# A change to a kernel

A Trainium2 kernel in Tile for eight cores. Each change is traced through the code before it is run; then its result is given, and at the end why.

## The inputs

From the reference program:

~~~python
D_MODEL = 1024
BATCH = 1
SEQ = 1024
DEPTH = 1
GRID_W = 64
HEAD_DIM = 64
NA_HEADS = 4
NA_ROWS_MAX = 8
NA_COLS = 16
SWA_Q_HEADS = 8
SWA_KV_HEADS = 2
SWA_WINDOW = 128
SWA_BLOCK = 128
POOL_WINDOWS = (2, 4, 8, 16)
POOL_GROUP_DIM = 64
D_A = NA_HEADS * HEAD_DIM
D_B = SWA_Q_HEADS * HEAD_DIM
D_BKV = SWA_KV_HEADS * HEAD_DIM
D_C = len(POOL_WINDOWS) * POOL_GROUP_DIM
D_MIX = D_A + D_B + D_C
D_IN = 3 * D_A + D_B + 2 * D_BKV + D_C
N_GROUPS = 4
EXPERTS_PER_GROUP = 8
N_EXPERTS = N_GROUPS * EXPERTS_PER_GROUP
TOP_K_INNER = 2
D_EXPERT = 256
RMS_EPS = 1e-6
kernel_name = 'hybrid_natten_swa_pool_hmoe_encoder'
_drawn_inputs = setup_float32
def setup_float32(seed: int = 0) -> dict:
    key = jax.random.key(0)
    ks = jax.random.split(key, 17)
    n = jax.random.normal
    f32 = jnp.float32
    return {
        'x': n(ks[0], (BATCH, SEQ, D_MODEL), f32),
        'norm1_g': 1.0 + 0.05 * n(ks[1], (DEPTH, D_MODEL), f32),
        'w_in': n(ks[2], (DEPTH, D_MODEL, D_IN), f32) * D_MODEL ** -0.5,
        'nat_bias': 0.2 * n(ks[3], (DEPTH, NA_HEADS, 2 * NA_ROWS_MAX - 1, 2 * NA_COLS - 1), f32),
        'swa_sink': n(ks[4], (DEPTH, SWA_Q_HEADS), f32),
        'pool_w': n(ks[5], (DEPTH, len(POOL_WINDOWS), POOL_GROUP_DIM, POOL_GROUP_DIM), f32) * POOL_GROUP_DIM ** -0.5,
        'pool_scale': 1.0 + 0.1 * n(ks[6], (DEPTH, D_C), f32),
        'w_out': n(ks[7], (DEPTH, D_MIX, D_MODEL), f32) * D_MIX ** -0.5,
        'norm2_g': 1.0 + 0.05 * n(ks[8], (DEPTH, D_MODEL), f32),
        'router_g_w': n(ks[9], (DEPTH, D_MODEL, N_GROUPS), f32) * D_MODEL ** -0.5,
        'router_g_b': 0.01 * n(ks[10], (DEPTH, N_GROUPS), f32),
        'router_e_w': n(ks[11], (DEPTH, D_MODEL, N_EXPERTS), f32) * D_MODEL ** -0.5,
        'router_e_b': 0.01 * n(ks[12], (DEPTH, N_EXPERTS), f32),
        'expert_w_gate': n(ks[13], (DEPTH, N_EXPERTS, D_MODEL, D_EXPERT), f32) * D_MODEL ** -0.5,
        'expert_w_up': n(ks[14], (DEPTH, N_EXPERTS, D_MODEL, D_EXPERT), f32) * D_MODEL ** -0.5,
        'expert_w_down': n(ks[15], (DEPTH, N_EXPERTS, D_EXPERT, D_MODEL), f32) * D_EXPERT ** -0.5,
        'final_g': 1.0 + 0.05 * n(ks[16], (D_MODEL,), f32),
    }
def setup_float32(seed=0):
    import zlib
    import numpy as np
    out = dict(_drawn_inputs(seed))
    spreads = {}
    factors = {'swa_sink': 2.83, 'router_g_b': 3.567, 'router_e_b': 5.039}
    for name, (base, spread) in spreads.items():
        noise = np.random.default_rng([zlib.crc32(name.encode()), seed]).standard_normal(out[name].shape)
        drawn = base * np.exp(spread * noise) if base else spread * noise
        out[name] = __import__('jax').numpy.asarray(drawn.astype(out[name].dtype))
    for name, factor in factors.items():
        out[name] = (out[name] * factor).astype(out[name].dtype)
    return out
def setup_inputs():
    return {k: jnp.asarray(v).astype(jnp.bfloat16) for k, v in setup_float32(0).items()}
~~~

## The kernel

This version passes the check below. Parts that the changes do not touch are left out, as marked.

~~~python
import contextlib
import numpy as np
import concourse.bass as bass
from concourse import mybir
from concourse.libnrt import PhysicalAddress, get_dma_mask_from_physical, logical_to_physical_core_id
F32 = mybir.dt.float32
BF = mybir.dt.bfloat16
U32 = mybir.dt.uint32
ALU = mybir.AluOpType
ACT = mybir.ActivationFunctionType
AX = mybir.AxisListType
NEG = -1.0e30
C = 22
H2 = C // 2
PIECES = (0, 16, 44, 72, 100, 128)
G8 = [list(range(8))]
def input_shard_spec():
    return {}
def _bf16(a):
    import ml_dtypes
    return np.ascontiguousarray(a.astype(ml_dtypes.bfloat16))
def _tables():
    absd = np.full((8, 128, 384), 1.0e30, np.float32)
    nam = np.full((8, 2, 64, 74), NEG, np.float32)
    pa = np.zeros((8, 128, 4, 128), np.float32)
    pe = np.zeros((8, 128, 4, 128), np.float32)
    cs = np.clip(np.arange(64) - 8, 0, 48)
    for c in range(8):
        bs = min(max(c - 1, 0), 5)
        bn = min(max(c - 2, 0), 3)
        q = c * 128 + np.arange(128)[:, None]
        k = bs * 128 + np.arange(384)[None, :]
        d = np.abs(k - q)
        absd[c] = np.where(d <= 128, d, 1.0e30)
        for col in range(64):
            nam[c, :, col, cs[col] : cs[col] + 16] = 0.0
        for i in range(2):
            rs = min(max(2 * c + i - 4, 0), 8)
            for y in range(10):
                if rs <= 2 * bn + y < rs + 8:
                    nam[c, i, :, 64 + y] = 0.0
        for g, w in enumerate((2, 4, 8, 16)):
            for t in range(128):
                T = c * 128 + t
                lo, hi = max(T - w // 2, 0), min(T + w // 2, 1024)
                inv = 1.0 / (hi - lo)
                for s in range(lo, hi):
                    if c * 128 <= s < c * 128 + 128:
                        pa[c, s - c * 128, g, t] += inv
                    else:
                        o = s % 128
                        pe[c, 16 * (s // 128) + (o if o < 8 else o - 112), g, t] += inv
                pa[c, t, g, t] -= 1.0
    return absd, nam.reshape(8, 128, 74), pa.reshape(8, 128, 512), np.concatenate([pe[..., 0:8], pe[..., 120:128]], axis=3).reshape(8, 128, 64)
def kernel(tc, ins, outs):
    nc = tc.nc
    V, S, P, T, Y = nc.vector, nc.scalar, nc.gpsimd, nc.tensor, nc.sync
    x, out = ins["x"][0], outs[0][0]
    absd_h, nam_h, pa_h, pe_h = _tables()
    absd_d = nc.inline_tensor(_bf16(absd_h), name="absd")
    nam_d = nc.inline_tensor(_bf16(nam_h), name="nam")
    pa_d = nc.inline_tensor(_bf16(np.concatenate([pa_h, pe_h], axis=2)), name="pa")
    eye = np.eye(128, dtype=np.float32)
    edge = np.concatenate([eye[:, 0:8], eye[:, 120:128]], axis=1)
    tri_d = nc.inline_tensor(_bf16(np.concatenate([np.triu(np.ones((128, 128), np.float32)), edge], axis=1)), name="tri")
    cst = np.concatenate([eye, np.tile(np.arange(1, C + 1, dtype=np.float32), (128, 1)), np.tile(np.arange(8, dtype=np.float32), (128, 1))], axis=1)
    cst_d = nc.inline_tensor(np.ascontiguousarray(cst), name="cst")
    scr = nc.dram_tensor("biasrows", [4, 21, 64], BF)
    w_in, w_out = ins["w_in"][0], ins["w_out"][0]
    eg, eu, ed = ins["expert_w_gate"][0], ins["expert_w_up"][0], ins["expert_w_down"][0]
    with (
        tc.sbuf_pool(name="cp", bufs=1) as cp,
        tc.sbuf_pool(name="wk", bufs=2) as wk,
        tc.psum_pool(name="ps", bufs=1) as ps,
    ):
        def pA(shape, dt=F32, name="pA"):
            return ps.tile(shape, dt, name=name, tag="A", bufs=4)
        def pT(shape, dt=F32, name="pT"):
            return ps.tile(shape, dt, name=name, tag="T", bufs=2)
        def pO(shape, dt=F32, name="pO"):
            return ps.tile(shape, dt, name=name, tag="O", bufs=2)
        def sb(shape, dt, name, tag=None):
            return cp.tile(shape, dt, name=name, tag=tag or name)
        def wload(q, t, c0, n, lo=0, hi=8):
            return q.dma_start(
                out=t[:, lo:hi], in_=w_in[128 * lo : 128 * hi, c0 : c0 + n].rearrange("(c p) n -> p c n", p=128)
            )
        def after(dma, earlier, kind=mybir.DependencyClass.Sync):
            tc.add_manual_dep(dma.ins, earlier.ins.name, mybir.DependencyInfo(kind, mybir.DependencyReason.DATA))
        with tc.manual_schedule():
            def awake(n, tile):
                for i in range(n):
                    T.matmul(tile, lhsT=zero[:, 0:128], rhs=zero[:, 0 : tile.shape[-1]], start=True, stop=True)
            kvb = sb([128, 256], BF, "kvb")
            kva = sb([128, 512], BF, "kva_own")
            ksw = sb([128, 3, 256], BF, "ksw")
            kna = sb([128, 5, 512], BF, "kna")
            ue_all = sb([128, 256], BF, "ue_all")
            oT = sb([128, 8, 128], BF, "oT")
            P.memset(kna[:].rearrange("p a b -> p (a b)").bitcast(F32), 0.0)
            exchange = contextlib.ExitStack()
            with tc.sbuf_pool(name="none", bufs=1):
                cc = exchange.enter_context(tc.collective(replica_groups=G8, shared_outs=[ksw[:], kna[:], ue_all[:]], sems=3))
                NOSYNC = mybir.DependencyClass.NoSync
                wkvb = sb([128, 8, 256], BF, "wkvb")
                wkva = sb([128, 2, 8, 256], BF, "wkva")
                wqb = sb([128, 2, 8, 256], BF, "wqb")
                wqa = sb([128, 8, 256], BF, "wqa")
                wcu = sb([128, 8, 256], BF, "wcu")
                xo = sb([128, 1024], BF, "xo")
                cstt = sb([128, 128 + C + 8], F32, "cstt")
                idf = cstt[:, 0:128]
                iotaC = cstt[:, 128 : 128 + C]
                iota8 = cstt[:, 128 + C : 128 + C + 8]
                S.dma_start(out=cstt[:], in_=cst_d[:, :])
                grow = sb([18, 128], BF, "grow")
                S.dma_start(out=grow[0:8], in_=ins["norm1_g"][0].rearrange("(c p) -> c p", p=128))
                wload(S, wkvb, 1280, 256, 0, 4)
                warm = sb([128, 1], F32, "warm")
                V.memset(warm[:], 0.0)
                S.activation(out=warm[:], in_=warm[:], func=ACT.Exp)
                pid = Y.partition_id()
                Y.dma_start(out=xo[:], in_=x[bass.ds(pid * 128, 128), :])
                wload(Y, wkvb, 1280, 256, 4, 8)
                absd = sb([128, 384], BF, "absd")
                Y.dma_start(out=absd[:], in_=absd_d[bass.ds(pid, 1)].rearrange("o p f -> p (o f)"))
                wload(Y, wqb[:, 0], 768, 256)
                nb = sb([4, 15, 31], BF, "nb")
                S.dma_start(out=nb[:], in_=ins["nat_bias"][0])
                sink = sb([128, 8], BF, "sink")
                S.dma_start(out=sink[:], in_=bass.AP(ins["swa_sink"][0:1, :].tensor, 0, [[0, 128], [1, 8]]))
                namt = sb([128, 74], BF, "namt")
                Y.dma_start(out=namt[:], in_=nam_d[bass.ds(pid, 1)].rearrange("o p f -> p (o f)"))
                wload(Y, wkva[:, 0], 256, 256)
                wload(Y, wkva[:, 1], 512, 256, 0, 4)
                zero = sb([128, 512], BF, "zero")
                V.memset(zero[:], 0.0)
                nhalf = sb([128, 1], F32, "nhalf")
                P.memset(nhalf[:], -0.5)
                onesf = sb([128, 128], F32, "onesf")
                P.memset(onesf[:], 1.0)
                onesb = sb([128, 1], BF, "onesb")
                P.memset(onesb[:], 1.0)
                l8 = sb([128, 8], F32, "l8")
                V.memset(l8[:], NEG)
                pb = sb([4, 21, 64], BF, "pb")
                P.memset(pb[:], 0.0)
                qs = sb([128, 8, 128], BF, "qs")
                qn = sb([128, 4, 128], BF, "qn")
                V.memset(qs[:], 0.0)
                P.memset(qn[:], 0.0)
                idb = sb([128, 128], BF, "idb")
                V.tensor_copy(out=idb[:], in_=idf)
                wup = pO([128, 512], name="wup")
                for i in range(7):
                    T.matmul(wup[:], lhsT=zero[:, 0:128], rhs=zero[:], start=True, stop=True)
                gtp1 = pT([128, 8], BF, "gtp1")
                T.transpose(gtp1[:], grow[0:8], idb[0:8, 0:8])
                g1f = sb([128, 8], F32, "g1f")
                V.tensor_copy(out=g1f[:], in_=gtp1[:])
                def rstd_of(ss, name):
                    m = sb([128, 1], F32, name + "m")
                    if ss.shape[-1] == 1:
                        P.tensor_scalar(out=m[:], in0=ss[:], scalar1=1e-6, scalar2=None, op0=ALU.add)
                    elif ss.shape[-1] == 2:
                        P.tensor_scalar(out=m[:], in0=ss[:, 0:1], scalar1=ss[:, 1:2], scalar2=1e-6, op0=ALU.add, op1=ALU.add)
                    else:
                        P.tensor_scalar(out=ss[:, 3:4], in0=ss[:, 0:1], scalar1=ss[:, 1:2], scalar2=1e-6, op0=ALU.add, op1=ALU.add)
                        P.tensor_tensor(out=m[:], in0=ss[:, 2:3], in1=ss[:, 3:4], op=ALU.add)
                    r = sb([128, 1], F32, name)
                    P.tensor_tensor(out=r[:], in0=m[:], in1=nhalf[:], op=ALU.pow)
                    return r
# ... lines 173 to 178 left out
                for hh in range(2):
                    xtp = pT([128, 4, 128], BF, "xtp")
                    for k in range(4):
                        T.transpose(xtp[:, k], xo[:, 512 * hh + 128 * k : 512 * hh + 128 * k + 128], idb[:])
                    V.tensor_tensor(out=hT[:, 4 * hh : 4 * hh + 4], in0=xtp[:], in1=g1f[:, 4 * hh : 4 * hh + 4].unsqueeze(2).broadcast_to([128, 4, 128]), op=ALU.mult)
                    S.copy(out=xTr[:, 4 * hh : 4 * hh + 4], in_=xtp[:])
                diag = sb([128, 128], F32, "diag")
                V.tensor_scalar(out=diag[:], in0=idf, scalar1=rs1[:], scalar2=None, op0=ALU.mult)
                V.tensor_copy(out=pb[:, 3:18, 17:48], in_=nb[:, :, ::-1])
                Y.dma_start(out=scr[:, :, :], in_=pb[:])
# ... lines 189 to 191 left out
                rbp = pA([128, 128], F32, "rbp")
                T.matmul(rbp[:], lhsT=onesf[:], rhs=diag[:], start=True, stop=True)
                vpb = pA([128, 128], name="vpb")
                for k in range(8):
                    T.matmul(vpb[:], lhsT=hT[:, k], rhs=wkvb[:, k, 128:256], start=k == 0, stop=k == 7)
                rb = sb([128, 128], F32, "rb")
                V.tensor_copy(out=rb[:], in_=rbp[:])
                kvb_k = V.tensor_tensor(out=kvb[:, 0:128], in0=kpb[:], in1=rb[:], op=ALU.mult)
                kvb_v = S.activation(out=kvb[:, 128:256], in_=vpb[:], func=ACT.Copy, scale=rs1[:])
                def neighbours(window, own, first, needs, sem):
                    for arm in tc.SwitchCoreId([mybir.EngineType.Pool], n=128):
# ... lines 203 to 205 left out
                        for r in sorted(range(8), key=lambda r: abs(r - rank)):
# ... lines 207 to 211 left out
                            if r in needs(rank):
                                total += bin(get_dma_mask_from_physical(phys[r], phys[rank])).count("1")
                        cc.wait_inc(sem, total, acquire=[window[:]])
                def first_s(r):
                    return min(max(r - 1, 0), 5)
                def first_n(r):
                    return min(max(r - 2, 0), 3)
                def needs_s(r):
                    return range(first_s(r), first_s(r) + 3)
                def needs_n(r):
                    top = [min(max(row - 4, 0), 8) for row in (2 * r, 2 * r + 1)]
                    return range(top[0] // 2, (top[1] + 7) // 2 + 1)
                vpid = V.partition_id()
                V.tensor_copy(out=ksw[:, bass.ds((vpid >= 1) + (vpid >= 7), 1)], in_=kvb[:].unsqueeze(1))
                neighbours(ksw, kvb, first_s, needs_s, cc.sems[0])
                wv_1 = wload(Y, wkva[:, 1], 512, 256, 4, 8)
# ... lines 228 to 230 left out
                nam = sb([128, 10, 64], BF, "nam")
                P.tensor_tensor(out=nam[:], in0=namt[:, 0:64].unsqueeze(1).broadcast_to([128, 10, 64]), in1=namt[:, 64:74].unsqueeze(2).broadcast_to([128, 10, 64]), op=ALU.add)
                namf = nam[:].rearrange("p a b -> p (a b)")
                nsink = sb([128, 8], F32, "nsink")
                V.tensor_scalar(out=nsink[:], in0=sink[:], scalar1=-1.0, scalar2=None, op0=ALU.mult)
                bias_s = sb([128, 8, 384], BF, "bias_s")
                def swa_bias(heads):
                    for h in heads:
                        if h < 4:
                            V.tensor_scalar(out=bias_s[:, h], in0=absd[:], scalar1=-(2.0 ** -(h + 1)), scalar2=None, op0=ALU.mult)
                        else:
                            S.mul(bias_s[:, h], absd[:], -(2.0 ** -(h + 1)))
                sinkf = sb([128, 8], F32, "sinkf")
                def swa_q(kvh):
                    qp = pA([128, 2, 128], name="qp")
                    for m in range(2):
                        for k in range(8):
                            T.matmul(qp[:, m], lhsT=wqb[:, kvh, k, 128 * m : 128 * m + 128], rhs=hT[:, k], start=k == 0, stop=k == 7)
                    for half in range(2):
                        o = qs[64 * kvh : 64 * kvh + 64, 4 * kvh : 4 * kvh + 4].rearrange("p (m t) f -> p t m f", t=2)[:, half]
                        V.scalar_tensor_tensor(out=o, in0=qp[64 * half : 64 * half + 64], scalar=0.125, in1=rb[64 * half : 64 * half + 64].unsqueeze(1).broadcast_to([64, 2, 128]), op0=ALU.mult, op1=ALU.mult)
                evac = []
                def natten_k():
                    kpa = pO([128, 2, 128], name="kpa")
                    for m in range(2):
                        for k in range(8):
                            T.matmul(kpa[:, m], lhsT=wkva[:, 0, k, 128 * m : 128 * m + 128], rhs=hT[:, k], start=k == 0, stop=k == 7)
                    return kpa
                def natten_v():
                    vpa = pO([128, 256], name="vpa")
                    for k in range(8):
                        T.matmul(vpa[:], lhsT=hT[:, k], rhs=wkva[:, 1, k], start=k == 0, stop=k == 7)
                    return vpa
                def natten_send(vpa):
                    evac.append(S.activation(out=kva[:, 256:512], in_=vpa[:], func=ACT.Copy, scale=rs1[:]))
                    wload(Y, wqa, 0, 256)
                def natten_exchange():
                    V.tensor_copy(out=kna[:, bass.ds((vpid >= 1) + (vpid >= 2) + (vpid >= 6) + (vpid >= 7), 1)], in_=kva[:].unsqueeze(1))
                    neighbours(kna, kva, first_n, needs_n, cc.sems[1])
                    d0 = 9 - ((pid >= 1) + (pid >= 2) + (pid >= 6) + (pid >= 7)) * 2
                    for h in (0, 2):
                        for i in range(2):
                            base = scr[h, bass.ds(d0 - i, 12), :]
                            src = bass.AP(base.tensor, base.offset + 33, [[1, 64], [21 * 64, 2], [1, 640]])
                            third = Y.dma_start(out=btr[64 * i : 64 * i + 64, h : h + 2], in_=src)
                            for e in evac:
# ... lines 277 to 279 left out
                def natten_q():
                    qpa = pA([128, 2, 128], name="qpa")
                    for m in range(2):
                        for k in range(8):
                            T.matmul(qpa[:, m], lhsT=wqa[:, k, 128 * m : 128 * m + 128], rhs=hT[:, k], start=k == 0, stop=k == 7)
                    for half in range(2):
                        r = slice(64 * half, 64 * half + 64)
                        o = qn[r].rearrange("p (m t) f -> p t m f", t=2)[:, half]
                        V.scalar_tensor_tensor(out=o, in0=qpa[r], scalar=0.125, in1=rb[r].unsqueeze(1).broadcast_to([64, 2, 128]), op0=ALU.mult, op1=ALU.mult)
                btr = sb([128, 4, 640], BF, "btr")
                later = []
                fourth = []
                def late(out_, in_):
                    later.append(Y.dma_start(out=out_, in_=in_))
# ... lines 294 to 306 left out
                def w_out_load(hh):
                    late(wo[:, 2 * hh : 2 * hh + 2], w_out[256 * hh : 256 * hh + 256].rearrange("(c p) n -> p c n", p=128))
                def loads():
# ... lines 310 to 312 left out
                    late(grow[16:18], ins["pool_scale"][0].rearrange("(c p) -> c p", p=128))
                    late(pat[:], pa_d[bass.ds(pid, 1)].rearrange("o p f -> p (o f)"))
                    late(pw[:], ins["pool_w"][0].rearrange("g a b -> a g b"))
                    n = len(later)
# ... lines 317 to 319 left out
                    late(wr[:, :, 4:36], ins["router_e_w"][0].rearrange("(c p) n -> p c n", p=128))
                    late(rb_[:, 0:4], bass.AP(ins["router_g_b"][0:1, :].tensor, 0, [[0, 128], [1, 4]]))
                    late(rb_[:, 4:36], bass.AP(ins["router_e_b"][0:1, :].tensor, 0, [[0, 128], [1, 32]]))
                    late(g2b[:], bass.AP(ins["norm2_g"][0:1, :].tensor, 0, [[0, 128], [1, 1024]]))
                    big = [later[n + 1], later[n + 2]]
                    for hh in (3,):
# ... lines 326 to 328 left out
                    def gate(e):
                        late(wg[e][:], eg[bass.ds(pid + 8 * e, 1)].rearrange("o (c p) n -> p (o c) n", p=128))
                        late(wu[e][:], eu[bass.ds(pid + 8 * e, 1)].rearrange("o (c p) n -> p (o c) n", p=128))
                    def down(e):
                        late(wd[e][:], ed[bass.ds(pid + 8 * e, 1)].rearrange("o (c p) n -> p (o c) n", p=128))
                    gate(0)
                    gate(1)
# ... lines 336 to 343 left out
                    down(3)
                    late(gf[:], bass.AP(ins["final_g"][:].tensor, 0, [[0, 128], [1, 1024]]))
                    for i in range(2, len(big)):
                        after(big[i], big[i - 2])
# ... lines 348 to 353 left out
                def pool_u():
                    up = pO([128, 256], name="up")
                    for k in range(8):
                        T.matmul(up[:], lhsT=hT[:, k], rhs=wcu[:, k], start=k == 0, stop=k == 7)
                    S.activation(out=uo[:], in_=up[:], func=ACT.Copy, scale=rs1[:])
                def pool_edges():
                    uep = pO([16, 256], name="uep")
                    T.matmul(uep[:], lhsT=tri[:, 128:144], rhs=uo[:], start=True, stop=True)
                    ue_ready = S.copy(out=ue[:], in_=uep[:])
                    after(fourth[0], ue_ready)
                    inc = cc.remote_dma_broadcast_einops(ue_all[:], ue[:], remote_sem=cc.sems[2], repeat="R p f -> S (R p) f")
                    cc.wait_inc(cc.sems[2], inc, acquire=[ue_all[:]])
                pool = {}
                def pool_d():
                    dp = pA([64, 4, 128], name="dp")
                    for g in range(4):
                        gs = slice(64 * g, 64 * g + 64)
                        T.matmul(dp[:, g], lhsT=uo[:, gs], rhs=pa[:, g], start=True, stop=False)
                        T.matmul(dp[:, g, 0:8], lhsT=ue_all[:, gs], rhs=pet[:, g, 0:8], start=False, stop=False)
                        T.matmul(dp[:, g, 120:128], lhsT=ue_all[:, gs], rhs=pet[:, g, 8:16], start=False, stop=True)
                    pool["dp"] = dp
                def pool_out():
                    ocp = pA([128, 2, 128], name="ocp")
                    for g in range(4):
                        T.matmul(ocp[64 * (g % 2) : 64 * (g % 2) + 64, g // 2], lhsT=pw[:, g], rhs=dT[:, g], start=True, stop=True)
                    V.tensor_tensor(out=oT[:, 6:8], in0=ocp[:], in1=pscf.unsqueeze(2).broadcast_to([128, 2, 128]), op=ALU.mult)
                nm = sb([128, 16], F32, "nm")
                den = sb([128, 12], F32, "den")
# ... lines 382 to 385 left out
                def scores_s(pair):
                    pr = wk.tile([128, 768], BF, name="pr", tag="pr", bufs=4)
                    probs[pair] = pr
                    sps = []
                    for i in range(2):
                        sp = pA([128, 384], name="sp")
                        T.matmul(sp[:], lhsT=qs[:, 2 * pair + i], rhs=ksw[:, :, 0:128], start=True, stop=True)
                        sps.append(sp)
                    for i in range(2):
                        h = 2 * pair + i
                        sneg = wk.tile([128, 640], F32, name="sneg", tag="sneg", bufs=3)
                        m = nm[:, 4 + h : 5 + h]
                        V.tensor_tensor_reduce(out=sneg[:, 0:384], in0=sps[i][:], in1=bias_s[:, h], scale=-1.0, scalar=nsink[:, h : h + 1], op0=ALU.add, op1=ALU.min, accum_out=m)
                        S.activation(out=pr[:, 384 * i : 384 * i + 384], in_=sneg[:, 0:384], func=ACT.Exp, scale=-1.0, bias=m, accum_out=den[:, 4 + h : 5 + h])
                scn = {}
                def scores_n(h):
                    kc = 128 * (h // 2)
                    spa = pA([128, 384], name="spa")
                    spb = pA([128, 256], name="spb")
                    for sp, lo, n in ((spa, 0, 3), (spb, 3, 2)):
                        T.matmul(sp[:], lhsT=idb[:], rhs=btr[:, h, 128 * lo : 128 * (lo + n)].rearrange("p (a b) -> p a b", b=64)[:, :, ::-1], start=True, stop=False)
                        T.matmul(sp[:], lhsT=qn[:, h], rhs=kna[:, lo : lo + n, kc : kc + 128], start=False, stop=True)
                    sneg = wk.tile([128, 640], F32, name="sneg", tag="sneg", bufs=3)
                    scn[h] = spa, spb, sneg
                def softmax_n(h, part):
                    spa, spb, sneg = scn[h]
                    if part == 0:
                        V.tensor_tensor_reduce(out=sneg[:, 0:384], in0=spa[:], in1=namf[:, 0:384], scale=-1.0, scalar=3.0e38, op0=ALU.add, op1=ALU.min, accum_out=nm[:, 12 + h : 13 + h])
                    else:
                        V.tensor_tensor_reduce(out=sneg[:, 384:640], in0=spb[:], in1=namf[:, 384:640], scale=-1.0, scalar=nm[:, 12 + h : 13 + h], op0=ALU.add, op1=ALU.min, accum_out=nm[:, h : h + 1])
                        pr = wk.tile([128, 768], BF, name="pr", tag="pr", bufs=4)
                        probs[4 + h] = pr
                        S.activation(out=pr[:, 0:640], in_=sneg[:], func=ACT.Exp, scale=-1.0, bias=nm[:, h : h + 1], accum_out=den[:, h : h + 1])
                def turned(pair):
                    ptp = pT([128, 6, 128], BF, "ptp")
                    for b in range(6 if pair < 4 else 5):
                        T.transpose(ptp[:, b], probs[pair][:, 128 * b : 128 * b + 128], idb[:])
                    return ptp
                def evacuated(ptp, nblk, on_act):
                    pt = wk.tile([128, 6, 128], BF, name="pt", tag="pt", bufs=2)
                    if on_act:
                        S.copy(out=pt[:, 0:nblk], in_=ptp[:, 0:nblk])
                    else:
                        V.tensor_copy(out=pt[:, 0:nblk], in_=ptp[:, 0:nblk])
                    return pt
                def values_s(pair, pt):
                    for i in range(2):
                        h = 2 * pair + i
                        for b in range(3):
                            T.matmul(outp["s"][:, h], lhsT=pt[:, 3 * i + b], rhs=ksw[:, b, 128 + 64 * (h // 4) : 192 + 64 * (h // 4)], start=b == 0, stop=b == 2)
                def values_n(h, pt):
                    if h == 0:
                        outp["n"] = pO([128, 4, 64], name="op_n")
                    for b in range(5):
                        T.matmul(outp["n"][:, h], lhsT=pt[:, b], rhs=kna[:, b, 256 + 64 * h : 320 + 64 * h], start=b == 0, stop=b == 4)
                def normalized(o, lo, n):
                    V.tensor_tensor(out=osb[:, 64 * lo : 64 * (lo + n)].rearrange("p (a b) -> p a b", b=64), in0=o[:], in1=rden[:, lo : lo + n].unsqueeze(2).broadcast_to([128, n, 64]), op=ALU.mult)
                def transposed_out(lo, n):
                    otp = pA([128, 4, 128], BF, "otp")
                    for m in range(n // 2):
                        T.transpose(otp[:, m], osb[:, 64 * lo + 128 * m : 64 * lo + 128 * m + 128], idb[:])
                    V.tensor_copy(out=oT[:, lo // 2 : (lo + n) // 2], in_=otp[:, 0 : n // 2])
                dl = {}
                def project(n, ks):
                    lo, hi = parts[n]
                    if n not in dl:
                        dl[n] = pA([128, hi - lo], name="dl")
                    for k in ks:
                        k = k % 8
                        T.matmul(dl[n][:], lhsT=oT[:, k], rhs=wo[:, k, lo:hi], start=k == 2, stop=k == 7)
# ... lines 456 to 458 left out
                kpa = natten_k()
                evac.append(V.tensor_tensor(out=kva[:, 0:256].rearrange("p (a b) -> p a b", a=2), in0=kpa[:], in1=rb[:].unsqueeze(1).broadcast_to([128, 2, 128]), op=ALU.mult))
                swa_bias(range(4, 8))
                V.tensor_copy(out=sinkf[:], in_=sink[:])
# ... lines 463 to 471 left out
                t1 = turned(1)
                p1 = evacuated(t1, 6, True)
                outp["s"] = pO([128, 8, 64], name="op_s")
                awake(2, outp["s"][:].rearrange("p a b -> p (a b)"))
# ... lines 476 to 484 left out
                softmax_n(0, 1)
                p2 = evacuated(t2, 6, True)
                t3 = turned(3)
                softmax_n(1, 0)
                V.tensor_tensor(out=es[:], in0=nm[:, 4:12], in1=sinkf[:], op=ALU.add)
                S.activation(out=es[:], in_=es[:], func=ACT.Exp)
                softmax_n(1, 1)
# ... lines 492 to 494 left out
                softmax_n(2, 0)
                V.tensor_tensor(out=den[:, 4:12], in0=den[:, 4:12], in1=es[:], op=ALU.add)
                V.reciprocal(out=rden[:, 4:12], in_=den[:, 4:12])
                softmax_n(2, 1)
# ... lines 499 to 520 left out
                t2 = turned(6)
                p2 = evacuated(t2, 5, True)
                values_n(1, p1)
                t3 = turned(7)
# ... lines 525 to 548 left out
            whl = sb([128, 8, 72], BF, "whl")
            P.tensor_tensor(out=wrf[:], in0=wr[:], in1=g2f.unsqueeze(2).broadcast_to([128, 8, 36]), op=ALU.mult)
            P.tensor_copy(out=whl[:, :, 0:36], in_=wrf[:])
            P.tensor_tensor(out=whl[:, :, 36:72], in0=wrf[:], in1=whl[:, :, 0:36], op=ALU.subtract)
# ... lines 553 to 557 left out
            def logits(ks, rows, ends):
                for k in ks:
                    for j in range(2):
                        T.matmul(lgp[:], lhsT=rows[:, k], rhs=whl[:, k, 36 * j : 36 * j + 36], start=(rows is xTr and j == 0 and k == 0), stop=(ends and j == 1 and k == 7))
            dtps = {}
            def added(n):
                lo, hi = parts[n]
                V.tensor_tensor(out=x2[:, lo:hi], in0=dl[n][:], in1=xo[:, lo:hi], op=ALU.add)
            def rounded(n, on_act):
                lo, hi = parts[n]
                if on_act:
                    S.copy(out=dlb[:, lo:hi], in_=dl[n][:])
                else:
                    V.tensor_copy(out=dlb[:, lo:hi], in_=dl[n][:])
            def squared(n):
                lo, hi = parts[n]
                S.activation(out=junk[:, lo:hi], in_=x2[:, lo:hi], func=ACT.Square, scale=1.0 / 32.0, accum_out=ss2[:, n : n + 1])
            def turned_dl(ks):
                dtps[ks] = pT([128, 4, 128], BF, "dtp")
                for i, k in enumerate(ks):
                    T.transpose(dtps[ks][:, i], dlb[:, 128 * k : 128 * k + 128], idb[:])
# ... lines 579 to 581 left out
            def gained(lo, hi):
                P.tensor_tensor(out=x2g[:, lo:hi], in0=x2[:, lo:hi], in1=g2b[:, lo:hi], op=ALU.mult)
            rounded(0, True)
            added(0)
            gained(0, 512)
            turned_dl(first)
            rounded(1, True)
            rounded(2, True)
            added(1)
            squared(0)
# ... lines 592 to 594 left out
            partial = sb([128, 1], F32, "partial")
            P.tensor_scalar(out=partial[:], in0=ss2[:, 0:1], scalar1=ss2[:, 1:2], scalar2=1e-6, op0=ALU.add, op1=ALU.add)
            V.tensor_copy(out=dTt[:, 0:4], in_=dtps[first][:])
            logits(first, dTt, False)
            squared(2)
            V.tensor_copy(out=dTt[:, 4:8], in_=dtps[rest][:])
            logits(rest, dTt, True)
            rs2 = sb([128, 1], F32, "rs2")
            P.tensor_tensor(out=partial[:], in0=partial[:], in1=ss2[:, 2:3], op=ALU.add)
            P.tensor_tensor(out=rs2[:], in0=partial[:], in1=nhalf[:], op=ALU.pow)
            gained(512, 1024)
# ... lines 606 to 610 left out
            def low(lo, hi):
                P.tensor_tensor(out=x2h[:, 1, lo:hi], in0=x2[:, lo:hi], in1=x2h[:, 0, lo:hi], op=ALU.subtract)
            low(0, 512)
            lg = sb([128, 36], F32, "lg")
            V.scalar_tensor_tensor(out=l8[:, 0:4], in0=lgp[:, 0:4], scalar=rs2[:], in1=rb_[:, 0:4], op0=ALU.mult, op1=ALU.add)
            V.scalar_tensor_tensor(out=lg[:, 4:36], in0=lgp[:, 4:36], scalar=rs2[:], in1=rb_[:, 4:36], op0=ALU.mult, op1=ALU.add)
            gm = sb([128, 8], F32, "gm")
            V.max(out=gm[:], in_=l8[:])
            pen = sb([128, 4], F32, "pen")
            V.tensor_scalar(out=pen[:], in0=l8[:, 0:4], scalar1=gm[:, 0:1], scalar2=NEG, op0=ALU.is_lt, op1=ALU.mult)
            lm = sb([128, 32], F32, "lm")
            V.tensor_tensor(out=lm[:].rearrange("p (a b) -> p a b", a=4), in0=lg[:, 4:36].rearrange("p (a b) -> p a b", a=4), in1=pen[:].unsqueeze(2).broadcast_to([128, 4, 8]), op=ALU.add)
            em = sb([128, 8], F32, "em")
            V.max(out=em[:], in_=lm[:])
            Mb = sb([128, 32], BF, "Mb")
            V.tensor_scalar(out=Mb[:], in0=lm[:], scalar1=em[:, 1:2], scalar2=None, op0=ALU.is_ge)
            idle = pO([128, 512], name="idle")
            awake(6, idle[:])
            posp = pA([128, 32], name="posp")
            T.matmul(posp[:], lhsT=tri[:, 0:128], rhs=Mb[:], start=True, stop=True)
            novp = pA([1, 32], name="novp")
            T.matmul(novp[:], lhsT=onesb[:], rhs=Mb[:], start=True, stop=True)
            awake(2, idle[:])
            pos = sb([128, 32], F32, "pos")
            V.tensor_tensor(out=pos[:], in0=posp[:], in1=Mb[:], op=ALU.mult)
            ngm = sb([128, 1], F32, "ngm")
            S.mul(ngm[:], gm[:, 0:1], -1.0)
# ... lines 638 to 644 left out
            D = sb([128, 32, C], BF, "D")
            def onehot(j):
                V.tensor_tensor(
                    out=D[:, 8 * j : 8 * j + 8], in0=pos[:, 8 * j : 8 * j + 8].unsqueeze(2).broadcast_to([128, 8, C]),
                    in1=iotaC.unsqueeze(1).broadcast_to([128, 8, C]), op=ALU.is_equal,
                )
            onehot(0)
            onehot(1)
            M = 8 * H2
# ... lines 654 to 657 left out
            def gate_up(j, which=(0, 1)):
                for i in which:
                    w = (wg, wu)[i][j]
                    p = pA([128, 2, 2, 8, H2], name=("gps", "ups")[i])[:]
                    gu.setdefault(j, []).append(p)
                    for m in range(2):
                        for k in range(8):
                            T.matmul(p[:, m], lhsT=w[:, k, 128 * m : 128 * m + 128], rhs=xr_all[:, j, k // 4, :, k % 4].rearrange("p s (h a) -> p h s a", h=2), start=k == 0, stop=k == 7)
            def silu(j):
                sg = wk.tile([128, 2, 2, 8, H2], F32, name="sg", tag="sneg", bufs=3)
                S.activation(out=sg[:], in_=gu[j][0], func=ACT.Silu)
                return sg
            def scaled(j, sg):
                hx[j] = wk.tile([128, 2, 2, 8, H2], BF, name="hx", tag="hx")
                fl = "p m h s c -> p (m h s c)"
                V.tensor_tensor(out=hx[j][:].rearrange(fl), in0=sg[:].rearrange(fl), in1=gu[j][1].rearrange(fl), op=ALU.mult)
            def activated(j):
                scaled(j, silu(j))
            incs = []
            def gather(j, i):
                k = 2 * (i // 2) + 4 * (i % 2)
                gp = (pA, pT, pA, pO)[i]([128, 2, 8, C], name="gp") if j < 3 else (pT, pO)[i % 2]([128, 2, 8, C], name="gp")
                for n in range(2):
                    T.matmul(gp[:, n], lhsT=h2[:, 128 * (k + n) : 128 * (k + n) + 128], rhs=D[:, 8 * j : 8 * j + 8], start=True, stop=True)
                o = "p s k c -> p k s c"
                if i % 2:
                    return S.copy(out=xg_s[:, j, :, k - 4 : k - 2].rearrange(o), in_=gp[:])
                return V.tensor_copy(out=xg_v[:, j, :, k : k + 2].rearrange(o), in_=gp[:])
            def dispatch(j):
                incs.append(sum(cc.remote_dma_broadcast_einops(
                    xr_all[:, j, h].rearrange("p s k c -> p s (k c)"), xg[:, j].rearrange("p s k c -> p s (k c)"),
                    remote_sem=cc.sems[j], rearrange="R p S f -> S p R f",
                ) for h, xg in enumerate((xg_v, xg_s))))
            for j in range(3):
# ... lines 692 to 696 left out
                if j == 0:
                    low(512, 1024)
                    nov = sb([1, 1], U32, "nov")
                    V.tensor_reduce(out=nov[:], in_=novp[:], axis=AX.X, op=ALU.max)
            after(held[0], last)
            S.activation(out=warm[:], in_=warm[:], func=ACT.Silu)
# ... lines 703 to 720 left out
            esum = sb([128, 1], F32, "esum")
            V.tensor_tensor_reduce(out=ew[:], in0=eex[:], in1=Mb[:], scale=1.0, scalar=0.0, op0=ALU.mult, op1=ALU.add, accum_out=esum[:])
            wden = sb([128, 1], F32, "wden")
            V.tensor_tensor(out=wden[:], in0=esum[:], in1=gsum[:], op=ALU.mult)
            V.reciprocal(out=wden[:], in_=wden[:])
            W32 = sb([128, 32], F32, "W32")
            V.tensor_scalar(out=W32[:], in0=ew[:], scalar1=wden[:], scalar2=None, op0=ALU.mult)
            DW = sb([128, 4, 2, 8, H2], BF, "DW")
            for j in range(4):
                V.tensor_tensor(
                    out=DW[:, j].rearrange("p h s a -> p s h a"), in0=D[:, 8 * j : 8 * j + 8].rearrange("p s (h a) -> p s h a", h=2),
                    in1=W32[:, 8 * j : 8 * j + 8].unsqueeze(2).unsqueeze(3).broadcast_to([128, 8, 2, H2]),
                    op=ALU.mult,
                )
            gate_up(1)
            WT = sb([8 * H2, 8, 128], BF, "WT")
            wtp = pT([8 * H2, 8, 128], BF, "wtp")
            for j in range(4):
                for hh in range(2):
                    T.transpose(wtp[:, 2 * j + hh], DW[:, j, hh], idb[:])
            V.tensor_copy(out=WT[:], in_=wtp[:])
            activated(1)
            fin = sb([128, 8, 1024], BF, "fin", "wo")
            P.memset(fin[:, 1:8].rearrange("p a b -> p (a b)").bitcast(F32), 0.0)
            with tc.collective(replica_groups=G8, shared_outs=[y[:] for y in yr], sems=4) as cc:
                def down(j):
                    for hh in range(2):
                        for n in range(2):
                            yp = (pT, pO)[n]([M, 512], name="yp")
                            for m in range(2):
                                T.matmul(yp[:], lhsT=hx[j][:, m, hh], rhs=wd[j][:, m, 512 * n : 512 * n + 512], start=m == 0, stop=m == 1)
                            if n == 0:
                                V.tensor_copy(out=ys[j][:, hh, 0:512], in_=yp[:])
                            else:
                                S.copy(out=ys[j][:, hh, 512:1024], in_=yp[:])
                    return cc.remote_dma_broadcast_einops(yr[j][:], ys[j][:], remote_sem=cc.sems[j], rearrange="R (S a) h f -> S (R a) h f")
                incs = []
                for j in range(4):
                    incs.append(down(j))
                    if j < 2:
                        gate_up(j + 2)
                        activated(j + 2)
                for j in range(4):
                    cc.wait_inc(cc.sems[j], incs[j], acquire=[yr[j][:]])
            for j in range(4):
                for n in range(2):
                    for hh in range(2):
                        T.matmul(mos[n][:], lhsT=WT[:, 2 * j + hh], rhs=yr[j][:, hh, 512 * n : 512 * n + 512], start=False, stop=(j == 3 and hh == 1))
            novr = nc.values_load(nov[:], min_val=0, max_val=128)
            fw = [sb([128, 2048], BF, f"fw{i}", t)[:] for i, t in enumerate(("wg0", "wu0", "wd0"))]
            fb = sb([128, 2048], BF, "fb", "wg1")
            with tc.If(novr > C):
                wov = sb([128, 32], F32, "wov")
                V.tensor_scalar(out=wov[:], in0=pos[:], scalar1=C + 0.5, scalar2=None, op0=ALU.is_ge)
                V.tensor_tensor(out=wov[:], in0=wov[:], in1=W32[:], op=ALU.mult)
                fh = fb[:, 0:1024].rearrange("p (a b) -> p a b", a=8)
                fact = fb[:, 1024:1280]
                fat = fb[:, 1280:1536].rearrange("p (a b) -> p a b", a=2)
                V.memset(x2[:], 0.0)
                ftp = pT([128, 8, 128], BF, "ftp")
                for k in range(8):
                    T.transpose(ftp[:, k], h2[:, 128 * k : 128 * k + 128], idb[:])
                V.tensor_copy(out=fh, in_=ftp[:])
                with tc.For_i(0, 32, 1) as e:
                    for i, w in enumerate((eg, eu, ed)):
                        Y.dma_start(out=fw[i].rearrange("p (a b) -> p a b", a=(8, 8, 2)[i]), in_=w[bass.ds(e, 1)].rearrange("o (c p) n -> p (o c) n", p=128))
                    fgp = pT([128, 2, 256], name="fgu")
                    fgu = [fgp[:, 0], fgp[:, 1]]
                    for i in range(2):
                        wt = fw[i].rearrange("p (a b) -> p a b", a=8)
                        for k in range(8):
                            T.matmul(fgu[i], lhsT=fh[:, k], rhs=wt[:, k], start=k == 0, stop=k == 7)
                    fsg = wk.tile([128, 256], F32, name="fsg", tag="sneg", bufs=3)
                    S.activation(out=fsg[:], in_=fgu[0], func=ACT.Silu)
                    V.tensor_tensor(out=fact, in0=fsg[:], in1=fgu[1], op=ALU.mult)
                    fap = pT([128, 2, 128], BF, "fap")
                    for i in range(2):
                        T.transpose(fap[:, i], fact[:, 128 * i : 128 * i + 128], idb[:])
                    V.tensor_copy(out=fat, in_=fap[:])
                    fwc = wk.tile([128, 1], F32, name="fwc", tag="fwc")
                    V.tensor_copy(out=fwc[:], in_=wov[:, bass.ds(e, 1)])
                    wt = fw[2].rearrange("p (a b) -> p a b", a=2)
                    for n in range(2):
                        fy = pO([128, 512], name="fy")
                        xn = x2[:, 512 * n : 512 * n + 512]
                        for i in range(2):
                            T.matmul(fy[:], lhsT=fat[:, i], rhs=wt[:, i, 512 * n : 512 * n + 512], start=i == 0, stop=i == 1)
                        V.scalar_tensor_tensor(out=xn, in0=fy[:], scalar=fwc[:], in1=xn, op0=ALU.mult, op1=ALU.add)
                for n in range(2):
                    V.tensor_tensor(out=mos[n][:], in0=mos[n][:], in1=x2[:, 512 * n : 512 * n + 512], op=ALU.add)
            ss3 = sb([128, 5], F32, "ss3")
            x3 = sb([128, 1024], F32, "x3", "kna")
            for n in range(2):
                h = slice(512 * n, 512 * n + 512)
                S.activation(out=junk[:, h], in_=mos[n][:], func=ACT.Square, scale=1.0 / 32.0, accum_out=ss3[:, n : n + 1])
                V.tensor_tensor(out=x3[:, h], in0=mos[n][:], in1=gf[:, h], op=ALU.mult)
            rs3 = sb([128, 1], F32, "rs3")
            P.tensor_scalar(out=ss3[:, 4:5], in0=ss3[:, 0:1], scalar1=ss3[:, 1:2], scalar2=1e-6, op0=ALU.add, op1=ALU.add)
            P.tensor_tensor(out=rs3[:], in0=ss3[:, 4:5], in1=nhalf[:], op=ALU.pow)
            of = sb([128, 1024], BF, "of", "bias_s")
            for lo, hi, on_act in ((0, 256, False), (256, 512, True), (512, 896, False), (896, 1024, True)):
                if on_act:
                    S.activation(out=of[:, lo:hi], in_=x3[:, lo:hi], func=ACT.Copy, scale=rs3[:])
                else:
                    V.tensor_scalar(out=of[:, lo:hi], in0=x3[:, lo:hi], scalar1=rs3[:], scalar2=None, op0=ALU.mult)
            Y.dma_start(out=out[0:128, :], in_=of[:])
            cut = [slice(lo, hi) for lo, hi in zip(PIECES, PIECES[1:])]
            with tc.collective(replica_groups=G8, shared_outs=[fin[:]], sems=len(cut)) as cc:
                for arm in tc.SwitchCoreId([mybir.EngineType.Pool], n=128):
                    rank = arm.logical % 8
                    top = logical_to_physical_core_id(arm.logical - rank, 0)
                    def engines(src):
                        bits = [1 << b for b in range(32) if get_dma_mask_from_physical(src, top) >> b & 1]
                        return sum(bits[:8])
                    if rank:
                        pa_ = PhysicalAddress.from_phys(top)
                        for i in range(len(cut)):
                            cc.remote_dma(fin[cut[i], rank], of[cut[i]], remote_sem=cc.sems[i], pid=pa_.pnc, routing_id=pa_.rid, dma_engine_mask=engines(arm.pa.phys))
                    else:
                        cc.wait_entry_barrier(synchronizes=[fin[:, 1:8]])
                        total = 0
                        for r in range(1, 8):
                            src = logical_to_physical_core_id(arm.logical + r, 0)
                            total += bin(engines(src)).count("1")
                        for i in range(len(cut)):
                            cc.wait_inc(cc.sems[i], total, acquire=[fin[cut[i], 1:8]])
# ... lines 847 to 849 left out
~~~

## The check

Each version is built for the chip and then run in the instruction-level simulator with its race detector on. The run must end, and the outputs must be finite and agree with the reference within bounds. A version can fail by a data race, a semaphore race, a deadlock, NaN or inf, wrong values, a read of memory that it has not written, or a refusal by the build. The simulator fills memory that was never written with NaN and refuses most reads of bytes that still belong to an earlier tile. Tile gives a tile its slot at its first write; tiles of one tag take their slots in the order in which the code first writes them, while other ready work may be reordered; a deadlock over slots is found when the kernel is built. The race detector takes semaphore waits and drains, with what follows from them, as order. Queue order serves between TensorE's matmuls and transposes, except in the row-tile case below; on another engine it does not order a compute instruction's write after an earlier compute instruction's read, whatever the distance. It also counts as data races, when nothing orders them, two engines on one PSUM bank and 32-partition quadrant, reads included; two matmuls from different row tiles of one tiling mode into one bank and quadrant; and two Pool instructions in which different Q7 cores both read or both write the same 16 partitions, the cores being counted from each operand's start partition. A wait on an engine's compute instruction covers its earlier compute instructions. Most reads of SBUF or PSUM bytes last written under another tensor's name are refused, padding included.

## Change 1, to the kernel above

~~~diff
--- before.py
+++ after.py
@@ -10,7 +10,7 @@
 ACT = mybir.ActivationFunctionType
 AX = mybir.AxisListType
 NEG = -1.0e30
-C = 22
+C = 20
 H2 = C // 2
 PIECES = (0, 16, 44, 72, 100, 128)
 G8 = [list(range(8))]
@@ -63,7 +63,7 @@
     eye = np.eye(128, dtype=np.float32)
     edge = np.concatenate([eye[:, 0:8], eye[:, 120:128]], axis=1)
     tri_d = nc.inline_tensor(_bf16(np.concatenate([np.triu(np.ones((128, 128), np.float32)), edge], axis=1)), name="tri")
-    cst = np.concatenate([eye, np.tile(np.arange(1, C + 1, dtype=np.float32), (128, 1)), np.tile(np.arange(8, dtype=np.float32), (128, 1))], axis=1)
+    cst = np.concatenate([eye, np.tile(np.arange(1, 33, dtype=np.float32), (128, 1))], axis=1)
     cst_d = nc.inline_tensor(np.ascontiguousarray(cst), name="cst")
     scr = nc.dram_tensor("biasrows", [4, 21, 64], BF)
     w_in, w_out = ins["w_in"][0], ins["w_out"][0]
@@ -108,10 +108,10 @@
                 wqa = sb([128, 8, 256], BF, "wqa")
                 wcu = sb([128, 8, 256], BF, "wcu")
                 xo = sb([128, 1024], BF, "xo")
-                cstt = sb([128, 128 + C + 8], F32, "cstt")
+                cstt = sb([128, 160], F32, "cstt")
                 idf = cstt[:, 0:128]
                 iotaC = cstt[:, 128 : 128 + C]
-                iota8 = cstt[:, 128 + C : 128 + C + 8]
+                iota32 = cstt[:, 128:160]
                 S.dma_start(out=cstt[:], in_=cst_d[:, :])
                 grow = sb([18, 128], BF, "grow")
                 S.dma_start(out=grow[0:8], in_=ins["norm1_g"][0].rearrange("(c p) -> c p", p=128))
@@ -781,7 +781,23 @@
                 for k in range(8):
                     T.transpose(ftp[:, k], h2[:, 128 * k : 128 * k + 128], idb[:])
                 V.tensor_copy(out=fh, in_=ftp[:])
-                with tc.For_i(0, 32, 1) as e:
+                cntp = pT([1, 32], name="cntp")
+                T.matmul(cntp[:], lhsT=onesb[:], rhs=Mb[:], start=True, stop=True)
+                over = sb([1, 32], F32, "over")
+                V.tensor_scalar(out=over[:], in0=cntp[:], scalar1=C + 0.5, scalar2=None, op0=ALU.is_ge)
+                nexp = sb([1, 1], U32, "nexp")
+                V.tensor_reduce(out=nexp[:], in_=over[:], axis=AX.X, op=ALU.add)
+                V.tensor_tensor(out=over[:], in0=over[:], in1=iota32[0:1], op=ALU.mult)
+                order = sb([1, 32], F32, "order")
+                for i in range(4):
+                    V.max(out=order[:, 8 * i : 8 * i + 8], in_=over[:])
+                    if i < 3:
+                        V.match_replace(out=over[:], in_to_replace=order[:, 8 * i : 8 * i + 8], in_values=over[:], imm_value=0.0)
+                chosen = sb([1, 32], U32, "chosen")
+                V.tensor_scalar(out=chosen[:], in0=order[:], scalar1=-1.0, scalar2=0.0, op0=ALU.add, op1=ALU.max)
+                count = nc.values_load(nexp[:], min_val=1, max_val=32)
+                with tc.For_i(0, count, 1) as nth:
+                    e = nc.values_load(chosen[:, bass.ds(nth, 1)], min_val=0, max_val=31)
                     for i, w in enumerate((eg, eu, ed)):
                         Y.dma_start(out=fw[i].rearrange("p (a b) -> p a b", a=(8, 8, 2)[i]), in_=w[bass.ds(e, 1)].rearrange("o (c p) n -> p (o c) n", p=128))
                     fgp = pT([128, 2, 256], name="fgu")
~~~

### Trace

1. Hunks in order.
- `C = 22` becomes `20`: H2 is 10, M is 80. It resizes D, DW, WT, the gather and gate/up PSUM tiles, hx, and the exchange buffers.
- `cst` becomes eye plus 1..32, 160 columns.
- `cstt` is `[128, 160]`. `iota8` goes, and `iota32` is columns 128 to 159.
- The overflow branch gains PSUM tile `cntp` (tag T), SBUF tiles `over`, `nexp`, `order` and `chosen`, and a loop of `count` trips. The expert number `e` is now loaded from `chosen` on each trip.

2. Constants. The DMA `out=cstt[:], in_=cst_d[:, :]` moves 128+32 = 160 columns on both sides. `iotaC` is columns 128 to 147, values 1..20, so `onehot` matches positions 1..20. The old width was 128+22+8 = 158, so growth is 8 bytes. No printed line reads `iota8`. Lines 638 to 644 and the other omitted ones cannot be judged, and nothing printed depends on that name.

3. Does the smaller C break a shape? The `gp` tile `[128,2,8,20]` F32 takes 2·8·20·4 = 1280 bytes, inside a 2048-byte bank. `gps`/`ups` `[128,2,2,8,10]` is also 1280. Each gather matmul has 8·20 = 160 columns. The rhs of gate/up splits `s (h a)` with h=2, a=10, giving 160 columns against `p[:, m]` of 2·8·10 = 160.

4. Combine path. `DW[:, j, hh]` is 8·10 = 80 columns, and its transpose lands in `wtp[:, 2*j+hh]` of `[80, 128]`. Eight of those at 256 bytes fill exactly 2048 bytes, one bank. `down` writes `yp` of `[M, 512]`: 80 output columns of lhsT against `hx[j][:, m, hh]`, which is 8·10. The last matmul contracts over 80 partitions of `WT` and `yr`. Eighty and 88 both round to three quadrants, so the reach in partitions is unchanged.

5. Do the semaphore totals follow? In `R (S a) h f -> S (R a) h f` a becomes 10, and 8·10 = 80 closes. The waits use `incs[j]`, the value returned by the very call that sends, so no written constant remains at 11. Dispatch adds two returned values per j. Its contiguous run is 4·20 bf16 = 160 bytes in place of 176. The declarations of `xr_all`, `xg_v`, `xg_s`, `ys` and `yr` lie in omitted lines and are not guessed at.

6. Does any token get lost at C = 20? A token whose position is 21 has no match in `iotaC`, so its D row is zero. `novr > C` is then 21 > 20, and the branch adds it through `pos >= 20.5`. Position 20 matches D and gives 0 in `wov`. No assignment is counted twice or dropped. If no expert of a core exceeds 20, the branch is skipped there.

7. `cntp` first. `T.matmul(cntp[:], lhsT=onesb[:], rhs=Mb[:], start=True, stop=True)` repeats the form of `novp`: K=128, M=1, N=32, bf16 inputs, output 128 bytes in one bank. `onesb` is written by Pool's memset and `Mb` by the `is_ge` on Vector. No printed line gives either tag to another tile. Tag T has two slots: `ftp` takes one and `cntp` the other, after the `yp` tiles have been copied out. `ftp` ends at the copy into `fh`, `cntp` at the write of `over`. In the loop `fgp` and `fap` then use both, with no live holder blocking them. The Trainium skill's PSUM page keeps engines apart by bank; `cntp` has its own bank, and its Vector reader depends on the matmul.

8. `over` is `[1,32]` F32 from one PSUM input with immediates, legal for Vector. A count of 21 gives 1.0, and 20 gives 0.0. `nexp` sums at most 32 ones into U32. The DVE computes in fp32, exact below 2^24, so the value is exact. Does the add into an integer output meet a builder check? The earlier `nov` reduction also writes U32, but with max, so it does not settle this. U32 is four bytes wide and the sum is an exact small integer. The Trainium skill does not say that such an output is refused; this remains a risk.

9. The product: `over * iota32[0:1]` turns expert e into e+1. Both inputs start at partition 0, the same quadrant, so the hazard of two SBUF inputs in different quadrants does not arise. `cstt` was filled by the opening DMA, and columns 150 to 159 come from the same DMA.

10. The sort by hand, with experts 3 and 17 over. `over` holds 4 and 18, the rest 0. Trip i=0: max gives 18, 4, 0,0,0,0,0,0, and match_replace clears 18 and 4; zeros matched become zeros. Trips 1 and 2 give zeros. Trip 3 takes the max without replacing. `order` has all 32 columns written. With all 32 over: i=0 gives 32..25, i=1 24..17, i=2 16..9, i=3 8..1. Nonzero values are distinct, so duplicates cannot remove a wrong one.

11. The in-place update reads and writes `over` on Vector with equal access patterns. The next `V.max` reads what it wrote. The Vector page warns that the per-op drain does not make a same-engine read-after-write safe; these are tile accesses outside any critical section, so the framework's recorded dependencies produce the waits.

12. `chosen`: 18 → 17, 4 → 3, 0 → max(-1, 0) = 0, so no negative number reaches U32. `nexp` is 2, and the first two entries are exactly the overfull experts. Bounds 0..31 and 1..32 hold: entering the branch means a column sum of at least 21, the same sum that `cntp` forms, so `count` is at least 1.

13. The loop. Trip 0 reads `chosen[0]` = 17, trip 1 reads 3; in the full case trip 16 reads 15 and trip 31 reads 0. `chosen` is written before the loop and never inside, so no trip races with a writer. `e` drives `w[bass.ds(e, 1)]` on Sync and `wov[:, bass.ds(e, 1)]` on Vector, both loaded from the same cell. `nc.values_load` with no engine list already serves `tc.If(novr > C)`. The load now has a register-held column, and the loop has a runtime end; nothing printed shows either refused.

14. Does skipping experts change the sum? For an expert with count at most 20 every `wov` entry in its column is 0, so the old trip added 0 to `x2`. `V.memset(x2[:], 0.0)` still precedes, and the add into `mos` follows. The summation order changes only in F32 over a few terms.

15. Does the branch, now perhaps taken, hide a fault? `fw` is rewritten by DMA each trip after its matmul readers, `fh` comes from h2, and `fy` has two O slots for two tiles per trip. Its Vector add names one PSUM input, `fy`. The final `mos` add also has one PSUM input, with x2 in SBUF. Nothing surfaces.

16. Space: `over`, `order` and `chosen` add 128 bytes each plus 32 for `nexp`. D alone shrinks by 32·2·2 = 128 bytes and DW by another 128, with exchange buffers beyond that. The growth from the new tiles is small.

17. Weighing. No certain fault was found. The riskiest new access is the runtime read `chosen[:, bass.ds(nth, 1)]`, closed by the clamp that writes all 32 columns of `chosen` before the loop. The remaining doubts are the builder's view of the integer add into `nexp` and of the runtime loop bound, which no printed line decides. The forecast is a pass, with a refusal by the build as the next most likely result.

Verdict before the run: it passes the check (chance of passing: 66 in 100).

### Result

The version was refused by the build.

~~~text
ValueError: Not accumulating in float32! This might be a precision bug. Fix or silence `with nc.allow_low_precision(reason=...):`
~~~

## Trying a fix

Step 8 raised this as a risk and left it open. The message's only printed match is change 1's `V.tensor_reduce` with `op=ALU.add` into U32 `nexp`; `nov` uses max. The repair chosen here is to sum in float32, then convert a count of at most 32 for `values_load`, without `allow_low_precision`.

~~~diff
--- before.py
+++ after.py
@@ -786,6 +786,8 @@
                 over = sb([1, 32], F32, "over")
                 V.tensor_scalar(out=over[:], in0=cntp[:], scalar1=C + 0.5, scalar2=None, op0=ALU.is_ge)
+                nexpf = sb([1, 1], F32, "nexpf")
+                V.tensor_reduce(out=nexpf[:], in_=over[:], axis=AX.X, op=ALU.add)
                 nexp = sb([1, 1], U32, "nexp")
-                V.tensor_reduce(out=nexp[:], in_=over[:], axis=AX.X, op=ALU.add)
+                V.tensor_copy(out=nexp[:], in_=nexpf[:])
                 V.tensor_tensor(out=over[:], in0=over[:], in1=iota32[0:1], op=ALU.mult)
                 order = sb([1, 32], F32, "order")
~~~

The reduction now accumulates into an F32 tile, and the copy turns a whole number from 1 to 32 into U32 exactly. The patch adds four bytes of data in one partition and one Vector copy, ordered by its tiles. The larger risk lies behind the first refusal: the loop with `count` as its end, and the load of `chosen` at the column `nth`, have not yet been built. A pass remains more likely than not. Chance of passing: 69 in 100.

The patched version passed the check.

The run confirms that the refusal is gone and that the runtime loop end and the register-held column of `chosen` build. The result does not show whether the overflow branch ran, and nothing ran on a chip. The patch cures the fault for the check: `nexpf` really is the F32 sum. It gives up no part of the change, at the price of one Vector copy. No other printed reduction adds into an integer tile.

## Why change 1 failed

The rule comes from the message: a `tensor_reduce` that adds must accumulate into a float32 output unless `nc.allow_low_precision` is opened around it. Before the change, the only printed reduction into a U32 tile was the one of `novp` into `nov`. It uses `ALU.max` and sums nothing; that this is what exempts it is inferred from its passing. Nothing else in the change was at fault under this check.

On a chip. The build refuses this version, so no program exists and nothing reaches a chip.

The trace in hindsight. Step 8 reached the deciding line and weighed it wrongly. It asked whether "the add into an integer output" meets a builder check, rightly saw that the `nov` reduction has max and so "does not settle this", and then left the point as a risk. That the sum is exact does not make the form legal. Step 17 ranked a pass above the refusal and called the read of `chosen` the riskiest access, though the reduction was the line refused.

The patched version's pass shows that the runtime loop end, the other doubt of step 17, is accepted. It also agrees with step 7's slot conclusion for tag T.

To carry over. When a change adds a `tensor_reduce` with `ALU.add`, check that its output tile is F32, or that `nc.allow_low_precision` encloses it, however small and exact the sum is. A passing reduction with `ALU.max` into U32 is no precedent for an add.
